# Spreading the convolution output projection and the attention gating over the slots of the attention loop

A Trainium2 kernel in Tile, reviewed for correctness before it was run.

## The reference

~~~python
import math
import jax, jax.numpy as jnp
from jax import lax
import numpy as np
D_MODEL = 1024
BATCH = 1
SEQ = 1024
DEPTH = 1
D_CONV = D_MODEL
CONV_WIDTH = 3
N_HEADS = 16
HEAD_DIM = 64
D_ATTN = N_HEADS * HEAD_DIM
ATTN_PATTERNS = ((128, 1), (512, 4), (2048, 16))
QB = 128
IN_COLS = 4 * D_CONV + 4 * D_ATTN + 2 * D_MODEL
EPS = 1e-6
kernel_name = "hybrid_gated_shortconv_dilated_alibi_attn"
def rms_norm(x, g):
    xf = x.astype(jnp.float32)
    y = xf * lax.rsqrt(jnp.mean(xf * xf, axis=-1, keepdims=True) + EPS)
    return (y * g.astype(jnp.float32)).astype(x.dtype)
def alibi_slopes(n_heads):
    return jnp.exp2(-8.0 * jnp.arange(1, n_heads + 1, dtype=jnp.float32) / n_heads)
def causal_depthwise_conv(u, w):
    return lax.conv_general_dilated(
        u, w.astype(u.dtype)[:, None, :], window_strides=(1,),
        padding=[(CONV_WIDTH - 1, 0)],
        dimension_numbers=("NWC", "WIO", "NWC"),
        feature_group_count=u.shape[-1])
def dilated_window_attention(q, k, v, window, dilation, slopes):
    B, S, H, Dh = q.shape
    d = dilation
    win = window // dilation
    assert win == QB
    L = S // d
    nb = -(-L // QB)
    Lp = nb * QB
    def to_sub(t):
        t = t.reshape(B, L, d, H, Dh)
        return jnp.pad(t, ((0, 0), (0, Lp - L), (0, 0), (0, 0), (0, 0)))
    qs = (to_sub(q) * (Dh ** -0.5)).reshape(B, nb, QB, d, H, Dh)
    def key_blocks(t):
        tp = jnp.pad(to_sub(t), ((0, 0), (QB, 0), (0, 0), (0, 0), (0, 0)))
        prev = tp[:, :Lp].reshape(B, nb, QB, d, H, Dh)
        cur = tp[:, QB:QB + Lp].reshape(B, nb, QB, d, H, Dh)
        return jnp.concatenate([prev, cur], axis=2)
    kb = key_blocks(k)
    vb = key_blocks(v)
    s = jnp.einsum("bnqrhe,bnkrhe->bnrhqk", qs, kb,
                   preferred_element_type=jnp.float32)
    q_loc = jnp.arange(QB)[:, None] + QB
    k_loc = jnp.arange(2 * QB)[None, :]
    delta = q_loc - k_loc
    key_sub = jnp.arange(nb)[:, None] * QB - QB + jnp.arange(2 * QB)[None, :]
    valid = ((delta >= 0) & (delta <= win))[None] & (key_sub >= 0)[:, None, :]
    bias = -slopes[:, None, None] * (d * delta).astype(jnp.float32)[None]
    s = jnp.where(valid[None, :, None, None], s + bias, -jnp.inf)
    m = jnp.max(s, axis=-1, keepdims=True)
    p = jnp.exp(s - m)
    den = jnp.sum(p, axis=-1)
    lse = m[..., 0] + jnp.log(den)
    o = jnp.einsum("bnrhqk,bnkrhe->bnqrhe", p, vb.astype(jnp.float32))
    o = o / jnp.transpose(den, (0, 1, 4, 2, 3))[..., None]
    o = o.reshape(B, Lp, d, H, Dh)[:, :L].reshape(B, S, H, Dh)
    lse = jnp.transpose(lse, (0, 1, 4, 2, 3)).reshape(B, Lp, d, H)[:, :L].reshape(B, S, H)
    return o, lse
def mixture_of_dilations(q, k, v, slopes):
    outs, lses = [], []
    for window, dilation in ATTN_PATTERNS:
        o, lse = dilated_window_attention(q, k, v, window, dilation, slopes)
        outs.append(o)
        lses.append(lse)
    alpha = jax.nn.softmax(jnp.stack(lses, axis=0), axis=0)
    o = jnp.sum(alpha[..., None] * jnp.stack(outs, axis=0), axis=0)
    return o.astype(q.dtype)
def hybrid_mixer(h, w_in, b_merge, conv_w, w_out_conv, w_out_attn, w_o):
    B, S, _ = h.shape
    proj = jnp.einsum("bsd,dc->bsc", h, w_in)
    splits = np.cumsum([D_CONV] * 4 + [D_ATTN] * 4 + [D_MODEL])
    xc, bg, cg, zc, q, k, v, za, g_conv, g_attn = jnp.split(proj, splits, axis=-1)
    c = causal_depthwise_conv(cg * xc, conv_w)
    y_conv = jnp.einsum("bsc,cd->bsd", jax.nn.silu(zc) * bg * c, w_out_conv)
    shp = (B, S, N_HEADS, HEAD_DIM)
    o = mixture_of_dilations(q.reshape(shp), k.reshape(shp), v.reshape(shp),
                             alibi_slopes(N_HEADS)).reshape(B, S, D_ATTN)
    y_attn = jnp.einsum("bsc,cd->bsd", jax.nn.silu(za) * o, w_out_attn)
    g_conv = jax.nn.sigmoid(g_conv + b_merge[:D_MODEL])
    g_attn = jax.nn.sigmoid(g_attn + b_merge[D_MODEL:])
    merged = g_conv * y_conv + g_attn * y_attn
    return jnp.einsum("bsd,de->bse", merged, w_o)
def setup_inputs(seed: int = 0) -> dict:
    key = jax.random.key(seed)
    ks = jax.random.split(key, 10)
    f32 = jnp.float32
    x = jax.random.normal(ks[0], (BATCH, SEQ, D_MODEL), f32)
    norm_g = 1.0 + 0.02 * jax.random.normal(ks[1], (DEPTH, D_MODEL), f32)
    w_in = jax.random.normal(ks[2], (DEPTH, D_MODEL, IN_COLS), f32) * D_MODEL ** -0.5
    b_merge = 0.01 * jax.random.normal(ks[3], (DEPTH, 2 * D_MODEL), f32)
    conv_w = jax.random.normal(ks[4], (DEPTH, CONV_WIDTH, D_CONV), f32) * CONV_WIDTH ** -0.5
    w_out_conv = jax.random.normal(ks[5], (DEPTH, D_CONV, D_MODEL), f32) * D_CONV ** -0.5
    w_out_attn = jax.random.normal(ks[6], (DEPTH, D_ATTN, D_MODEL), f32) * D_ATTN ** -0.5
    w_o = jax.random.normal(ks[7], (DEPTH, D_MODEL, D_MODEL), f32) * D_MODEL ** -0.5
    final_g = 1.0 + 0.02 * jax.random.normal(ks[8], (D_MODEL,), f32)
    return {"x": x, "norm_g": norm_g, "w_in": w_in, "b_merge": b_merge,
            "conv_w": conv_w, "w_out_conv": w_out_conv, "w_out_attn": w_out_attn,
            "w_o": w_o, "final_g": final_g}
def reference(x, norm_g, w_in, b_merge, conv_w, w_out_conv, w_out_attn, w_o, final_g):
    h = x
    for layer in range(DEPTH):
        u = rms_norm(h, norm_g[layer])
        h = h + hybrid_mixer(u, w_in[layer], b_merge[layer], conv_w[layer],
                             w_out_conv[layer], w_out_attn[layer], w_o[layer])
    return rms_norm(h, final_g)
_drawn_inputs = setup_inputs
def setup_inputs(seed=0):
    import zlib
    import numpy as np
    out = dict(_drawn_inputs(seed))
    spreads = {}
    factors = {'norm_g': 3.994, 'b_merge': 29.547, 'final_g': 8.952}
    for name, (base, spread) in spreads.items():
        noise = np.random.default_rng([zlib.crc32(name.encode()), seed]).standard_normal(out[name].shape)
        drawn = base * np.exp(spread * noise) if base else spread * noise
        out[name] = __import__('jax').numpy.asarray(drawn.astype(out[name].dtype))
    for name, factor in factors.items():
        out[name] = (out[name] * factor).astype(out[name].dtype)
    return out
~~~

## The kernel before

This version passed the check below.

~~~python
import math
from contextlib import ExitStack
import numpy as np
import concourse.bass as bass
import concourse.tile as tile
from concourse import mybir
from concourse.masks import make_identity
from concourse._compat import with_exitstack
F32 = mybir.dt.float32
F32R = mybir.dt.float32r
AF = mybir.ActivationFunctionType
OP = mybir.AluOpType
PSUM = bass.MemoryType.PSUM
DRAM = bass.MemoryType.DRAM
P = 128
S = 1024
D = 1024
NK = D // P
NH = 16
ACTP = 5
ACTL = 3
WARM = 6
WARM2 = 8
WARM3 = 12
HD = 64
NP = NH // 2
NB = S // P
EPS = 1e-6
BIG = 1e30
SLOPES = [float(np.exp2(np.float32(-8.0 * (i + 1) / NH))) for i in range(NH)]
def f(ap):
    return ap.bitcast(F32)
@with_exitstack
def layer(ctx, tc, x, norm_g, w_blk, w_v, b_merge, conv_w, w_conv, w_attn, w_o, final_g, tab, sel_in, selb_in, out):
    nc = tc.nc
    ctx.enter_context(nc.allow_low_precision("float32 operands are split exactly into float32r pairs"))
    const = ctx.enter_context(tc.tile_pool(name="const", bufs=1, reuse_waits="tile"))
    wr = ctx.enter_context(tc.tile_pool(name="wr", bufs=4, reuse_waits="tile"))
    small = ctx.enter_context(tc.tile_pool(name="small", bufs=4, reuse_waits="tile"))
    dram = ctx.enter_context(tc.tile_pool(name="dram", bufs=1, space=DRAM))
    ps = ctx.enter_context(tc.tile_pool(name="ps", bufs=1, space=PSUM))
    ident = const.tile([P, P], F32, name="ident")
    make_identity(nc, ident)
    one = const.tile([P, 1], F32, name="one")
    nc.vector.memset(one, 1.0)
    nc.scalar.activation(one, one, AF.Sqrt)
    bm = const.tile([P, 16], F32, name="bm")
    nc.gpsimd.dma_start(bm, b_merge)
    cw = const.tile([P, NK, 3], F32, name="cw")
    nc.gpsimd.dma_start(cw, conv_w)
    v_dram = dram.tile([NP, P, NB * 256], F32, name="v_dram")
    o_dram = dram.tile([NP, P, S], F32, name="o_dram")
    m_dram = dram.tile([NK, P, S], F32, name="m_dram")
    r_dram = dram.tile([NP, 32, P], F32, name="r_dram")
    z_dram = dram.tile([NK, P, S], F32, name="z_dram")
    y_dram = dram.tile([2, NK, P, S], F32, name="y_dram")
    g_dram = dram.tile([2, NK, P, S], F32, name="g_dram")
    qk_dram = dram.tile([NP, 4, P, S], F32, name="qk_dram")
    turn = {}
    def bank(first=0, n=8):
        i = turn[first, n] = (turn.get((first, n), -1) + 1) % n
        return ps.tile([P, 512], F32, tag=f"bank{first + i}", name="bank")
    def split(hi, lo, src, eng=None):
        nc.scalar.copy(hi, src)
        (eng or nc.vector).tensor_sub(lo, src, f(hi))
    def load_w(src, eng=None, after=None):
        raw = wr.tile([P, NK, P], F32, tag="raw", name="raw")
        if after is not None:
            nc.vector.tensor_copy(raw[:, 0, 0:1], after)
        nc.sync.dma_start(raw, src)
        hi = wp.tile([P, NK, P], F32R, name="w_hi")
        lo = wp.tile([P, NK, P], F32R, name="w_lo")
        split(hi, lo, raw, eng)
        return hi, lo
    def mm3(pt, w, m, h):
        whi, wlo = w
        t = slice(h * 512, h * 512 + 512)
        for k, (mhi, mlo) in enumerate(m):
            nc.tensor.matmul(pt, whi[:, k, :], mhi[:, t], start=(k == 0), stop=False)
            nc.tensor.matmul(pt, whi[:, k, :], mlo[:, t], start=False, stop=False)
            nc.tensor.matmul(pt, wlo[:, k, :], mhi[:, t], start=False, stop=(k == NK - 1))
    def rstd_of(ss, y):
        a = small.tile([P, 1], F32, name="rs_a")
        nc.vector.tensor_scalar(a, ss, 1.0 / D, EPS, op0=OP.mult, op1=OP.add)
        r = small.tile([P, 1], F32, name="rs_r")
        nc.scalar.activation(r, a, AF.Sqrt)
        y0 = small.tile([P, 1], F32, name="rs_y")
        nc.vector.reciprocal(y0, r)
        t = small.tile([P, 1], F32, name="rs_t")
        nc.vector.scalar_tensor_tensor(t, y0, y0, a, op0=OP.mult, op1=OP.mult)
        nc.vector.tensor_scalar(y, t, -3.0, y0, op0=OP.add, op1=OP.mult)
    u_cm = tc.tile_pool(name="upool", bufs=1, side="right", reuse_waits="tile")
    upool = u_cm.__enter__()
    H = NK // 2
    def pair_of(pool, name):
        return (pool.tile([P, H, 512], F32R, name=f"{name}_hi", bufs=1), pool.tile([P, H, 512], F32R, name=f"{name}_lo", bufs=1))
    ub = {n: pair_of(upool, n) for n in ("b11", "b21", "b22", "t1", "t2", "t3", "t4")}
    with tc.tile_pool(name="p0", bufs=2, reuse_waits="tile") as p0:
        gb = p0.tile([P, D], F32, name="gb", bufs=1)
        xt = {}
        def load_x(i):
            xt[i] = p0.tile([P, D], F32, name="xt", bufs=3)
            nc.sync.dma_start(xt[i], x[i * P:(i + 1) * P, :])
        def piece(c, d, kh):
            raw = wr.tile([P, 2, 512], F32, tag="raw", name="raw")
            k = 4 * d + 2 * kh
            nc.sync.dma_start(raw, w_v[c, :, k:k + 2, :])
            return raw
        def operand(raw, eng=None):
            hi = p0.tile([P, 2, 512], F32R, name="v_hi", bufs=4)
            lo = p0.tile([P, 2, 512], F32R, name="v_lo", bufs=4)
            split(hi, lo, raw, eng)
            return hi, lo
        nc.scalar.dma_start(gb[0:1], norm_g)
        ones = const.tile([1, P], F32, name="ones")
        nc.vector.memset(ones, -0.5)
        def warm(n):
            pt = bank(5, 1)
            for _ in range(n):
                nc.tensor.transpose(pt[:, :P], ident, ident)
        load_x(0)
        raws = [piece(0, 0, 0), piece(0, 0, 1)]
        load_x(1)
        raws += [piece(0, 1, 0), piece(0, 1, 1)]
        load_x(2)
        warm(WARM)
        for h in range(2):
            pt = bank(6, 2)
            nc.tensor.matmul(pt, ones, gb[0:1, h * 512:h * 512 + 512], start=True, stop=True)
            nc.scalar.copy(gb[:, h * 512:h * 512 + 512], pt)
        warm(WARM2)
        def normed(t):
            if t + 3 < NB:
                load_x(t + 3)
            sq = p0.tile([P, D], mybir.dt.bfloat16, name="sq", bufs=1)
            ss = small.tile([P, 1], F32, name="ss")
            nc.scalar.activation(sq, xt[t], AF.Square, accum_out=ss)
            rs = small.tile([P, 1], F32, name="rs")
            rstd_of(ss, rs)
            xs = xt[t]
            cut = 512 if t == 0 else D
            for g in range(2):
                gs = slice(g * 512, g * 512 + cut)
                if g * 512 % cut == 0:
                    nc.vector.scalar_tensor_tensor(xs[:, gs], xt[t][:, gs], rs, gb[:, gs], op0=OP.mult, op1=OP.mult)
                pt = bank(6, 2).rearrange("p (k q) -> p k q", k=4)
                for k in range(4):
                    nc.tensor.transpose(pt[:, k, :], xs[:, (4 * g + k) * P:(4 * g + k + 1) * P], ident)
                yield pt
        def into(n, j, src, eng=None):
            tt = slice(j * P, (j + 1) * P)
            split(ub[n][0][:, :, tt], ub[n][1][:, :, tt], src, eng)
        def sums(j):
            c12 = p0.tile([P, H, P], F32, name="c12", bufs=1)
            t1, t2, t4 = (p0.tile([P, H, P], F32, name="ts", bufs=2) for _ in range(3))
            for n, pt in enumerate(normed(H + j)):
                if n == 0:
                    nc.vector.tensor_sub(t1, pt, c1[j][:, 0])
                    nc.scalar.copy(c12, pt)
                    into("t1", j, t1)
                else:
                    into("b22", j, pt)
                    nc.vector.tensor_sub(t2, pt, t1)
                    nc.vector.tensor_sub(c12, pt, c12)
            into("t2", j, t2)
            into("t3", j, c12)
            nc.vector.tensor_sub(t4, c1[j][:, 1], t2)
            into("t4", j, t4)
        def prod(pt, n, j, kh, op, first=False):
            tt = slice(j * P, (j + 1) * P)
            bhi, blo = ub[n]
            hi, lo = op
            for i in range(2):
                k = 2 * kh + i
                more = dict(skip_group_check=not first)
                nc.tensor.matmul(pt, bhi[:, k, tt], hi[:, i, :], start=first and k == 0, stop=False, **more)
                nc.tensor.matmul(pt, bhi[:, k, tt], lo[:, i, :], start=False, stop=False, **more)
                nc.tensor.matmul(pt, blo[:, k, tt], hi[:, i, :], start=False, stop=k == H - 1, **more)
        def emit(c, t, v):
            v2 = p0.tile([P, 8, 2, HD], F32R, name="v2", bufs=2)
            split(v2[:, :, 0, :], v2[:, :, 1, :], v.rearrange("p (h d) -> p h d", h=8))
            nc.sync.dma_start(
                v_dram[4 * c:4 * c + 4, :, t * 256:(t + 1) * 256].rearrange("n p e -> p n e"),
                f(v2).rearrange("p (n a) s d -> p n (a s d)", n=4))
        def added(c, t, pt, v):
            vc = p0.tile([P, 512], F32, name="vc")
            nc.vector.tensor_add(vc, pt, v)
            emit(c, t, vc)
        chain = [ps.tile([P, 512], F32, tag=f"bank{j}", name="bank") for j in range(H)]
        x1, a1, c1 = [], [], []
        def first(j):
            c1.append(p0.tile([P, 2, H, P], F32, name="c1", bufs=4))
            for n, pt in enumerate(normed(j)):
                into(("b11", "b21")[n], j, pt)
                nc.scalar.copy(c1[j][:, n], pt)
        def early(j):
            for kh in range(2):
                prod(chain[j], "b11", j, kh, a1[kh], first=True)
            x1.append(p0.tile([P, 512], F32, name="keep1", bufs=2))
            nc.scalar.copy(x1[j], chain[j])
            pt = bank(4, 2)
            for kh in range(2):
                prod(pt, "b21", j, kh, a1[2 + kh], first=True)
            added(0, j, pt, x1[j])
        first(0)
        warm(WARM3)
        a1 += [operand(raws[0]), operand(raws[1])]
        first(1)
        a1 += [operand(raws[2]), operand(raws[3])]
        early(0)
        first(2)
        early(1)
        first(3)
        early(2)
        sums(0)
        early(3)
        sums(1)
        sum_ = []
        for kh in range(2):
            r1, r2 = piece(1, 0, kh), piece(1, 1, kh)
            nc.vector.tensor_add(r1, r1, r2)
            sum_.append(r1)
        s1 = [operand(r) for r in sum_]
        for kh in range(2):
            nc.vector.tensor_sub(sum_[kh], sum_[kh], piece(0, 0, kh))
        s2 = [operand(r) for r in sum_]
        sums(2)
        def product(n, pts, ops, first=False):
            for j in range(H):
                for kh in range(2):
                    prod(pts[j], n, j, kh, ops[kh], first)
        side, x5, u2 = [], [], []
        for j in range(H):
            side.append(ps.tile([P, 512], F32, tag=f"bank{4 + j}", name="bank"))
            for kh in range(2):
                prod(side[j], "t1", j, kh, s1[kh], first=True)
            x5.append(p0.tile([P, 2, 512], F32, tag="c1", name="keep5", bufs=4)[:, 0])
            nc.scalar.copy(x5[j], side[j])
            for kh in range(2):
                prod(chain[j], "t2", j, kh, s2[kh])
            if j % 2 == 0:
                two = p0.tile([P, 2, 512], F32, tag="xt", name="keep2", bufs=3)
            u2.append(two[:, j % 2])
            nc.scalar.copy(u2[j], chain[j])
            if j == 0:
                sums(3)
        for kh in range(2):
            nc.vector.tensor_sub(sum_[kh], piece(0, 1, kh), sum_[kh])
        product("b22", side, [operand(r) for r in sum_])
        for j in range(H):
            added(0, H + j, side[j], u2[j])
        ops = []
        for kh in range(2):
            r1, r2 = piece(0, 0, kh), piece(1, 0, kh)
            nc.vector.tensor_sub(r1, r1, r2)
            ops.append(operand(r1))
        product("t3", chain, ops)
        for j in range(H):
            added(1, H + j, chain[j], x5[j])
        product("t4", chain, [operand(piece(1, 1, kh)) for kh in range(2)])
        for j in range(H):
            emit(1, j, chain[j])
    T1, T2 = slice(0, 512), slice(512, 1024)
    pa_cm = tc.tile_pool(name="pa", bufs=2, side="right", reuse_waits="tile")
    pa = pa_cm.__enter__()
    pc_cm = tc.tile_pool(name="pc", bufs=1, reuse_waits="tile")
    pc = pc_cm.__enter__()
    def sec(c1, c2):
        raw = [wr.tile([P, NK, P], F32, name="raw") for _ in range(2)]
        for r, c in zip(raw, (c1, c2)):
            nc.sync.dma_start(r, w_blk[c])
        a11, a12, a21, a22 = raw[0][:, :H], raw[0][:, H:], raw[1][:, :H], raw[1][:, H:]
        sm = {n: pa.tile([P, H, P], F32, name=n, bufs=1) for n in ("s1", "s2", "s3", "s4")}
        nc.vector.tensor_add(sm["s1"], a21, a22)
        nc.vector.tensor_sub(sm["s2"], sm["s1"], a11)
        nc.vector.tensor_sub(sm["s3"], a11, a21)
        nc.vector.tensor_sub(sm["s4"], a12, sm["s2"])
        def prod(pt, a, b, first=False):
            hi = pa.tile([P, H, P], F32R, name="a_hi", bufs=3)
            lo = pa.tile([P, H, P], F32R, name="a_lo", bufs=3)
            split(hi, lo, a)
            mhi, mlo = ub[b]
            for k in range(H):
                more = dict(skip_group_check=not first)
                nc.tensor.matmul(pt, hi[:, k], mhi[:, k], start=first and k == 0, stop=False, **more)
                nc.tensor.matmul(pt, hi[:, k], mlo[:, k], start=False, stop=False, **more)
                nc.tensor.matmul(pt, lo[:, k], mhi[:, k], start=False, stop=k == H - 1, **more)
        def keep(name, pt):
            v = pa.tile([P, 512], F32, name=name)
            nc.scalar.copy(v, pt)
            return v
        def added(pt, v):
            o = pa.tile([P, 512], F32, name="sec_o", bufs=3)
            nc.vector.tensor_add(o, pt, v)
            return o
        chain = bank()
        prod(chain, a11, "b11", first=True)
        x1 = keep("x1", chain)
        own = bank()
        prod(own, a12, "b21", first=True)
        yield 0, T1, added(own, x1)
        side = bank()
        prod(side, sm["s1"], "t1", first=True)
        x5 = keep("x5", side)
        prod(chain, sm["s2"], "t2")
        u2 = keep("u2", chain)
        prod(side, sm["s4"], "b22")
        yield 0, T2, added(side, u2)
        prod(chain, sm["s3"], "t3")
        yield 1, T2, added(chain, x5)
        prod(chain, a22, "t4")
        yield 1, T1, chain
    def out_tile():
        return pa.tile([P, 512], F32, name="sg")
    for p in range(0, NP, 2):
        for s_ in range(2):
            for i, t, v in sec(32 + 8 * s_ + p, 33 + 8 * s_ + p):
                hi = pc.tile([P, 512], F32R, name="qk_hi", bufs=1)
                lo = pc.tile([P, 512], F32R, name="qk_lo", bufs=1)
                if s_ == 0:
                    nc.scalar.mul(hi, v, -0.125)
                    nc.vector.scalar_tensor_tensor(lo, v, -0.125, f(hi), op0=OP.mult, op1=OP.subtract)
                else:
                    split(hi, lo, v)
                nc.sync.dma_start(qk_dram[p + i, 2 * s_, :, t], f(hi))
                nc.sync.dma_start(qk_dram[p + i, 2 * s_ + 1, :, t], f(lo))
    for c in range(0, NK, 2):
        xc = pc.tile([P, 2, S], F32, name="xc", bufs=1)
        uu = pc.tile([P, 2, 2 + S], F32, name="uu", bufs=1)
        nc.gpsimd.memset(uu[:, :, 0:2], 0.0)
        for i, t, v in sec(c, c + 1):
            nc.scalar.copy(xc[:, i, t], v)
        for i, t, v in sec(16 + c, 17 + c):
            nc.vector.tensor_mul(uu[:, i, 2 + t.start:2 + t.stop], v, xc[:, i, t])
        cv = xc
        for i in range(2):
            w3 = cw[:, c + i]
            nc.scalar.mul(cv[:, i], uu[:, i, 2:2 + S], w3[:, 2:3])
            for j in (1, 0):
                nc.vector.scalar_tensor_tensor(cv[:, i], uu[:, i, j:j + S], w3[:, j:j + 1], cv[:, i], op0=OP.mult, op1=OP.add)
        for i, t, v in sec(8 + c, 9 + c):
            nc.vector.tensor_mul(cv[:, i, t], v, cv[:, i, t])
        for i, t, v in sec(24 + c, 25 + c):
            sg = out_tile()
            nc.scalar.activation(sg, v, AF.Sigmoid)
            nc.vector.tensor_mul(sg, v, sg)
            nc.vector.tensor_mul(sg, sg, cv[:, i, t])
            hi = pc.tile([P, 512], F32R, name="qk_hi", bufs=1)
            lo = pc.tile([P, 512], F32R, name="qk_lo", bufs=1)
            split(hi, lo, sg, nc.gpsimd)
            nc.sync.dma_start(y_dram[0, c + i, :, t], f(hi))
            nc.sync.dma_start(y_dram[1, c + i, :, t], f(lo))
    pc_cm.__exit__(None, None, None)
    at0 = ctx.enter_context(ExitStack())
    ap0 = at0.enter_context(tc.tile_pool(name="at0", bufs=1, reuse_waits="tile"))
    tb = ap0.tile([P, 2, S], F32, name="tb")
    nc.sync.dma_start(tb, tab)
    q2, kh, kl, bias = {}, {}, {}, {}
    def load_qk(hd, pool):
        p, a = divmod(hd, 2)
        n = slice(64 * a, 64 * a + 64)
        for dst, name, src in ((q2, "q2", (0, 1)), (kh, "kh", (2, 2)), (kl, "kl", (3, 3))):
            d = dst[hd] = pool.tile([P, S], F32R, name=name, bufs=1)
            for j in range(2):
                nc.sync.dma_start(f(d[64 * j:64 * j + 64]), qk_dram[p, src[j], n, :])
        bias[hd] = ap0.tile([P, S], F32, name="bias", bufs=2)
        if hd == 0:
            nc.vector.scalar_tensor_tensor(bias[hd], tb[:, 0, :], SLOPES[hd], tb[:, 1, :], op0=OP.mult, op1=OP.add)
        else:
            nc.gpsimd.tensor_scalar(bias[hd], tb[:, 0, :], SLOPES[hd], None, op0=OP.mult)
            nc.gpsimd.tensor_add(bias[hd], bias[hd], tb[:, 1, :])
    load_qk(0, ap0)
    CH = {1: [256], 2: [256], 3: [384], 4: [512], 5: [384, 256], 6: [512, 256], 7: [512, 384], 8: [512, 512]}
    den, pools = {}, []
    def scores(hd, b):
        p, a = divmod(hd, 2)
        if p not in den:
            den[p] = small.tile([P, 2, NB], F32, name="den", bufs=3)
        nk = (b + 1) * P
        prs[hd, b] = pr = (ap0 if b < 4 else pools[b - 4]).tile([P, 512 if b == 2 else nk], F32, name=f"pr{b}", bufs=2 if b >= 4 else 1)
        nm = None
        c0 = 0
        for n in CH[b + 1]:
            sc = bank(0, 2)
            qs = q2[hd][:, b * P:(b + 1) * P]
            nc.tensor.matmul(sc[:, :n], qs, kh[hd][:, c0:c0 + n], start=True, stop=False)
            nc.tensor.matmul(sc[:, :n], qs, kl[hd][:, c0:c0 + n], start=False, stop=True)
            m = min(n, nk - c0)
            off = S - nk + c0
            nm2 = small.tile([P, 1], F32, name="nm", bufs=6)
            nc.vector.tensor_tensor_reduce(
                pr[:, c0:c0 + m], sc[:, :m], bias[hd][:, off:off + m], 1.0,
                3.0e38 if nm is None else nm, OP.add, OP.min, nm2)
            nm = nm2
            c0 += n
            if c0 < nk:
                yield
        nc.scalar.activation(pr[:, :nk], pr[:, :nk], AF.Exp, bias=nm, scale=-1.0, accum_out=den[p][:, a, b:b + 1])
        yield
    HALVES = [(0, 1) if hd < NH - 1 else (1, 0) for hd in range(NH)]
    prs = {}
    START = (1, 6)
    for c in range(0, NK, 2):
        for i, t, v in sec(48 + c, 49 + c):
            sg = out_tile()
            nc.scalar.activation(sg, v, AF.Sigmoid)
            nc.vector.tensor_mul(sg, v, sg)
            nc.sync.dma_start(z_dram[c + i, :, t], sg)
    for s_ in range(2):
        for c in range(0, NK, 2):
            if (s_, c) == START:
                for b in range(4):
                    list(scores(0, b))
            for i, t, v in sec(56 + 8 * s_ + c, 57 + 8 * s_ + c):
                sg = out_tile()
                b = 8 * s_ + c + i
                nc.scalar.activation(sg, v, AF.Sigmoid, bias=bm[:, b:b + 1])
                nc.sync.dma_start(g_dram[s_, c + i, :, t], sg)
    pa_cm.__exit__(None, None, None)
    u_cm.__exit__(None, None, None)
    wp = ctx.enter_context(tc.tile_pool(name="wp", bufs=2, side="right", reuse_waits="tile"))
    y_cm = tc.tile_pool(name="yp", bufs=1, side="right", reuse_waits="tile")
    yp = y_cm.__enter__()
    ghi = yp.tile([P, NK, S], F32R, name="ghi")
    glo = yp.tile([P, NK, S], F32R, name="glo")
    wk_cm = tc.tile_pool(name="wkb", bufs=1, side="right", reuse_waits="tile")
    work = wk_cm.__enter__()
    wc = {}
    def conv_out(c, h, pool, banks=(7, 1)):
        if h == 0:
            gc = wr.tile([P, S], F32, tag="raw", name="raw")
            nc.sync.dma_start(gc, g_dram[0, c])
            wc[c] = load_w(w_conv[c], nc.gpsimd, den[0][:, 1, 0:1] if c == 0 else None), gc
        w, gc = wc[c]
        t = slice(h * 512, h * 512 + 512)
        py = bank(*banks)
        for k in range(NK):
            nc.tensor.matmul(py, w[0][:, k, :], ghi[:, k, t], start=(k == 0), stop=False)
            nc.tensor.matmul(py, w[0][:, k, :], glo[:, k, t], start=False, stop=False)
            nc.tensor.matmul(py, w[1][:, k, :], ghi[:, k, t], start=False, stop=(k == NK - 1))
            yield
        sg = pool.tile([P, 512], F32, tag="otmp", name="sg", bufs=1 if pool is not work else 3)
        nc.vector.tensor_mul(sg, py, gc[:, t])
        nc.sync.dma_start(m_dram[c, :, t], sg)
    ap1 = at0.enter_context(tc.tile_pool(name="at1", bufs=1, reuse_waits="tile"))
    am = {}
    def load_act(c, hi, lo):
        nc.sync.dma_start(f(hi), z_dram[c])
        nc.sync.dma_start(f(lo), o_dram[c])
        for h in range(2):
            t = slice(h * 512, h * 512 + 512)
            act = work.tile([P, 512], F32, tag="otmp", name="act", bufs=3)
            eng = nc.gpsimd if c < ACTP else nc.vector
            eng.tensor_mul(act, f(hi[:, t]), f(lo[:, t]))
            split(hi[:, t], lo[:, t], act, nc.gpsimd if c < ACTL else nc.vector)
        am[c] = hi, lo
    def act_tiles(*where):
        return [pool.tile([P, S], F32R, tag=tag, name=f"a_{tag}", bufs=bufs) for pool, tag, bufs in where]
    with (tc.tile_pool(name="atl", bufs=2, reuse_waits="tile") as atl, tc.tile_pool(name="atm", bufs=2, reuse_waits="tile") as atm,
          tc.tile_pool(name="atn", bufs=2, reuse_waits="tile") as atn, tc.tile_pool(name="at", bufs=2, reuse_waits="tile") as at):
        pools.extend((atm, atm, atn, atl))
        vp = {}
        sel = atl.tile([P, P], F32R, name="sel", bufs=1)
        sel_raw = wr.tile([P, S], F32, tag="raw", name="raw")
        nc.gpsimd.dma_start(sel_raw[:, :P], sel_in)
        nc.scalar.copy(sel, sel_raw[:, :P])
        rrows = [at.tile([P, S], F32R, name=f"rrow{i}", bufs=1) for i in range(1)]
        for rows in rrows:
            nc.gpsimd.memset(f(rows), 0.0)
        def load_v(hd):
            p, a = divmod(hd, 2)
            vp[hd] = at.tile([P, NB, P], F32R, name="vp")
            nc.sync.dma_start(f(vp[hd]), v_dram[p].rearrange("p (b a c) -> p a b c", b=NB, a=2)[:, a])
        ot = {}
        def groups(h):
            q = [4 * h + i for i in range(4)]
            full = [[(kb, q)] for kb in range(q[0] + 1)]
            return full + [[(q[1], q[1:]), (q[3], q[3:])], [(q[2], q[2:])]]
        def transposed(hd, keys):
            pt = bank(2, 3)
            n = 0
            for kb, qs in keys:
                for b in qs:
                    nc.tensor.transpose(pt[:, n:n + P], prs[hd, b][:, kb * P:(kb + 1) * P], ident)
                    n += P
            pp = at.tile([P, 2, 512], F32R, name="pp", bufs=3)
            split(pp[:, 0, :n], pp[:, 1, :n], pt[:, :n])
            return pp
        def values(hd, keys, pp, po):
            c0 = 0
            for kb, qs in keys:
                c1 = c0 + len(qs) * P
                oc = po[:, 512 - len(qs) * P:]
                for s_ in range(2):
                    nc.tensor.matmul(oc, vp[hd][:, kb, :], pp[:, s_, c0:c1], start=kb == 0 and s_ == 0,
                                     stop=s_ == 1, skip_group_check=kb > 0)
                c0 = c1
        def out_of(hd, h, po):
            p, a = divmod(hd, 2)
            t = slice(h * 512, h * 512 + 512)
            n = slice(64 * a, 64 * a + 64)
            tmp = atn.tile([P, 512], F32, name="otmp", bufs=1)
            nc.scalar.copy(tmp[n], po[0:64, :])
            nc.scalar.copy(ot[p][n, t], po[64:128, :])
            nc.gpsimd.tensor_add(ot[p][n, t], ot[p][n, t], tmp[n])
        rrow = {}
        def divide(p):
            r = small.tile([P, 16], F32, name="rden", bufs=2)
            nc.vector.reciprocal(r, den[p].rearrange("p a b -> p (a b)"))
            r2 = small.tile([P, 2, 16], F32R, name="rden2", bufs=2)
            split(r2[:, 0], r2[:, 1], r)
            pt = bank(2, 3)
            nc.tensor.transpose(pt[:32, :P], f(r2).rearrange("p s n -> p (s n)"), ident)
            rt = atn.tile([32, P], F32R, name="rt")
            nc.scalar.copy(rt, pt[:32, :P])
            if p == NP - 1:
                rrow[p] = rt
                return
            nc.sync.dma_start(r_dram[p], f(rt))
            rows = rrows[0]
            nc.sync.dma_start(f(rows[:4]), r_dram[p].rearrange("(r b) q -> r (b q)", r=4))
            rrow[p] = rows
        def gate_last(h):
            t = slice(h * 512, h * 512 + 512)
            nc.vector.tensor_mul(ot[NP - 1][:, t], ot[NP - 1][:, t], f(act7[0][:, t]))
        def last_act(hi, lo):
            p = NP - 1
            for h in range(2):
                t = slice(h * 512, h * 512 + 512)
                pb = bank(2, 3)
                for b in range(4):
                    nc.tensor.matmul(pb[:, b * P:(b + 1) * P], sel_b[:, (4 * h + b) * P:(4 * h + b + 1) * P], rrow[p], start=True, stop=True)
                nc.vector.tensor_mul(ot[p][:, t], pb, ot[p][:, t])
                split(hi[:, t], lo[:, t], ot[p][:, t])
            am[p] = hi, lo
        def spread(p):
            for h in range(2):
                t = slice(h * 512, h * 512 + 512)
                pb = bank(2, 3)
                nc.tensor.matmul(pb, sel, rrow[p][:, t], start=True, stop=True)
                nc.vector.tensor_mul(ot[p][:, t], pb, ot[p][:, t])
            nc.sync.dma_start(o_dram[p], ot[p])
        load_v(0)
        load_qk(1, ap1)
        FILLS = list(range(4, NH))
        FILL = len(FILLS)
        def whole(*a):
            for _ in conv_out(*a):
                pass
        slots = [(hd, h, g, keys) for hd in range(NH) for h in HALVES[hd] for g, keys in enumerate(groups(h))]
        tiles = [(hd, 4 * h + b) for hd in range(NH) for h in HALVES[hd] for b in range(4)][4:]
        chunks = (None for t in tiles for _ in scores(*t))
        AHEAD = (1, 0, 1, 1, 1, 1, 2, 1, 2, 2)
        PER = len(slots) // NH
        for _ in range(7):
            next(chunks)
        pps = {0: transposed(0, slots[0][3])}
        with tc.manual_schedule(engines={mybir.EngineType.PE}):
            for i, (hd, h, g, keys) in enumerate(slots):
                at_ = i % PER
                second = h != HALVES[hd][0]
                if at_ == 0:
                    if hd % 2 == 0:
                        ot[hd // 2] = atl.tile([P, S], F32, name="ot")
                    if hd + 1 < NH:
                        load_v(hd + 1)
                    fill = conv_out(*divmod(FILLS.index(hd), 2), atn) if hd in FILLS else iter(())
                if at_ == 1 and hd + 2 < NH:
                    load_qk(hd + 2, ap1 if hd % 2 else ap0)
                if second and g == 0:
                    if hd == NH - 2:
                        ab = ap0.tile([P, 2, S], F32R, tag="tb", name="a_tb")
                        load_act(0, ab[:, 0], ab[:, 1])
                        load_act(1, *act_tiles((ap0, "q2", 1), (ap0, "kh", 1)))
                        load_act(2, *act_tiles((ap0, "kl", 1), (ap0, "bias", 2)))
                    if hd == NH - 1:
                        load_act(3, *act_tiles((ap1, "q2", 1), (ap1, "kh", 1)))
                        act7 = act_tiles((ap1, "kl", 1), (ap0, "bias", 2))
                        nc.sync.dma_start(f(act7[0]), z_dram[NP - 1])
                        sel_b = atl.tile([32, S], F32R, tag="pr7", name="sel_b", bufs=2)
                        sel_raw = wr.tile([P, S], F32, tag="raw", name="raw")
                        nc.sync.dma_start(sel_raw[:32], selb_in)
                        nc.scalar.copy(sel_b, sel_raw[:32])
                        gate_last(1)
                if i + 1 < len(slots):
                    pps[i + 1] = transposed(slots[i + 1][0], slots[i + 1][3])
                for _ in range(AHEAD[at_]):
                    next(chunks, None)
                next(fill, None)
                if g == 0:
                    po = bank(5, 2)
                values(hd, keys, pps.pop(i), po)
                if i + 1 == len(slots) or slots[i + 1][1] != h or at_ == PER - 1:
                    out_of(hd, h, po)
                    c = 2 * hd + second - 1
                    if 0 <= c < NK:
                        for y, src in ((ghi, y_dram[0, c]), (glo, y_dram[1, c])):
                            nc.vector.tensor_copy(y[:, c, 0:1], den[hd // 2][:, hd % 2, 4 * h:4 * h + 1])
                            nc.sync.dma_start(f(y[:, c]), src)
                if at_ == PER - 1:
                    for _ in fill:
                        pass
                    if hd % 2 == 1:
                        divide(hd // 2)
                    elif hd:
                        spread(hd // 2 - 1)
        gate_last(0)
        last_act(*act7)
        whole(*divmod(FILL, 2), atn)
        for i in range(FILL + 1, 2 * NK):
            whole(*divmod(i, 2), work, (2, 3))
    cb_cm = tc.tile_pool(name="cb", bufs=1, reuse_waits="tile")
    cb = cb_cm.__enter__()
    load_act(4, *act_tiles((ap1, "diag0", 1), (ap1, "diag1", 1)))
    for c in range(5, NK - 1):
        load_act(c, *act_tiles((cb, f"hi{c}", 1), (cb, f"lo{c}", 1)))
    wk_cm.__exit__(None, None, None)
    y_cm.__exit__(None, None, None)
    work = ctx.enter_context(tc.tile_pool(name="work", bufs=2, side="right", reuse_waits="tile"))
    mp = ctx.enter_context(tc.tile_pool(name="mp", bufs=1, side="right", reuse_waits="tile"))
    mq = {n: tuple(mp.tile([P, H, 512], F32R, name=f"m{n}_{e}") for e in ("hi", "lo")) for n in ("b11", "b21", "b22", "t1", "t2")}
    row = mp.tile([P, H, 512], F32, name="m_row")
    mix = mp.tile([P, H, 512], F32, name="m_mix")
    def put(n, k, src):
        split(mq[n][0][:, k], mq[n][1][:, k], src)
    def merged(c, h, w, dst=None):
        t = slice(h * 512, h * 512 + 512)
        m1 = cb.tile([P, 512], F32, name="m1", bufs=2)
        nc.gpsimd.dma_start(m1, m_dram[c, :, t])
        gc = ap0.tile([P, 512], F32, tag=f"pr{2 + h}", name="gc", bufs=1)
        nc.gpsimd.dma_start(gc, g_dram[1, c, :, t])
        py = bank()
        mm3(py, w, [am[k] for k in range(NK)], h)
        sg = work.tile([P, 512], F32, name="sg", bufs=3)
        nc.vector.tensor_mul(sg, py, gc)
        dst = sg if dst is None else dst
        nc.vector.tensor_add(dst, sg, m1)
        return dst
    for c in range(NK):
        w = load_w(w_attn[c])
        k = c % H
        r, x_ = row[:, k], mix[:, k]
        left = merged(c, 0, w)
        put("b21" if c >= H else "b11", k, left)
        if c < H:
            merged(c, 1, w, r)
            nc.vector.tensor_sub(x_, r, left)
            put("t1", k, x_)
        else:
            right = merged(c, 1, w)
            nc.vector.tensor_sub(x_, right, x_)
            put("t2", k, x_)
            put("b22", k, right)
            nc.vector.tensor_sub(r, right, r)
            nc.vector.tensor_sub(x_, left, x_)
    def part(n, d, kh):
        raw = wr.tile([P, 2, 512], F32, tag="raw", name="raw")
        nc.sync.dma_start(raw, w_o[n, :, 4 * d + 2 * kh:4 * d + 2 * kh + 2, :])
        return raw
    def wide(raw, pool, **kw):
        hi = pool.tile([P, 2, 512], F32R, tag="w_hi", name="o_hi", **kw)
        lo = pool.tile([P, 2, 512], F32R, tag="w_lo", name="o_lo", **kw)
        split(hi, lo, raw)
        return hi, lo
    a11 = [wide(part(0, 0, kh), wp) for kh in range(2)]
    cb_cm.__exit__(None, None, None)
    at0.close()
    with tc.tile_pool(name="fo", bufs=1, reuse_waits="tile") as fo:
        xr = []
        for t in range(NB):
            xr.append(fo.tile([P, D], F32, name=f"xr{t}"))
            nc.sync.dma_start(xr[t], x[t * P:(t + 1) * P, :])
        fg = fo.tile([P, D], F32, name="fg")
        nc.gpsimd.dma_start(fg, final_g.to_broadcast([P, D]))
        nc.vector.tensor_scalar(fg, fg, -0.5, None, op0=OP.mult)
        ssq = [fo.tile([P, 2], F32, name=f"ssq{t}") for t in range(NB)]
        ready_ = [0] * NB
        def product(pts, n, ops, first=False):
            mhi, mlo = mq[n]
            more = dict(skip_group_check=not first)
            for j in range(H):
                tt = slice(j * P, (j + 1) * P)
                for k in range(H):
                    hi, lo = (o[:, k % 2, :] for o in ops[k // 2])
                    nc.tensor.matmul(pts[j], mhi[:, k, tt], hi, start=first and k == 0, stop=False, **more)
                    nc.tensor.matmul(pts[j], mhi[:, k, tt], lo, start=False, stop=False, **more)
                    nc.tensor.matmul(pts[j], mlo[:, k, tt], hi, start=False, stop=k == H - 1, **more)
                yield j, pts[j]
        def into_out(t, n, pt, last=False):
            cs = slice(n * 512, n * 512 + 512)
            nc.vector.tensor_add(xr[t][:, cs], pt, xr[t][:, cs])
            if not last:
                return
            sq = fo.tile([P, 512], mybir.dt.bfloat16, name="sq")
            nc.scalar.activation(sq, xr[t][:, cs], AF.Square, accum_out=ssq[t][:, n:n + 1])
            ready_[t] += 1
            if ready_[t] == 1:
                nc.vector.tensor_mul(xr[t][:, cs], xr[t][:, cs], fg[:, cs])
            else:
                fx = fo.tile([P, 512], F32, name="fx", bufs=2)
                nc.vector.tensor_mul(fx, xr[t][:, cs], fg[:, cs])
                ss = small.tile([P, 1], F32, name="ss")
                nc.vector.tensor_add(ss, ssq[t][:, 0:1], ssq[t][:, 1:2])
                rs = small.tile([P, 1], F32, name="rs")
                rstd_of(ss, rs)
                os_ = slice(512 - n * 512, 1024 - n * 512)
                nc.vector.tensor_scalar(fx, fx, rs, None, op0=OP.mult)
                nc.sync.dma_start(out[t * P:(t + 1) * P, cs], fx)
                nc.scalar.mul(xr[t][:, os_], xr[t][:, os_], rs)
                nc.sync.dma_start(out[t * P:(t + 1) * P, os_], xr[t][:, os_])
        chain = [ps.tile([P, 512], F32, tag=f"bank{j}", name="bank") for j in range(H)]
        side = [ps.tile([P, 512], F32, tag=f"bank{H + j}", name="bank") for j in range(H)]
        sm = []
        for kh in range(2):
            r1, r2 = part(1, 0, kh), part(1, 1, kh)
            nc.vector.tensor_add(r1, r1, r2)
            sm.append(r1)
        s1 = [wide(r, fo, bufs=2) for r in sm]
        for j, pt in product(chain, "b11", a11, first=True):
            into_out(j, 0, pt)
        for kh in range(2):
            nc.vector.tensor_sub(sm[kh], sm[kh], part(0, 0, kh))
        s2 = [wide(r, wp) for r in sm]
        for j, pt in product(side, "t1", s1, first=True):
            into_out(H + j, 1, pt)
        for kh in range(2):
            nc.vector.tensor_sub(sm[kh], part(0, 1, kh), sm[kh])
        s4 = [wide(r, fo, bufs=2) for r in sm]
        for j, pt in product(chain, "t2", s2):
            into_out(H + j, 0, pt)
        s3 = []
        for kh in range(2):
            r1, r2 = part(0, 0, kh), part(1, 0, kh)
            nc.vector.tensor_sub(r1, r1, r2)
            s3.append(wide(r1, wp))
        for n, old, src in (("t3", "t1", row), ("t4", "t2", mix)):
            hi, lo = mq[n] = tuple(mp.tile([P, H, 512], F32R, tag=f"m{old}_{e}", name=f"m{n}_{e}") for e in ("hi", "lo"))
            for k in range(0, H, 2):
                split(hi[:, k:k + 2], lo[:, k:k + 2], src[:, k:k + 2])
        for j, pt in product(side, "b22", s4):
            into_out(H + j, 0, pt, True)
        a12 = [wide(part(0, 1, kh), fo, bufs=2) for kh in range(2)]
        for j, pt in product(chain, "t3", s3):
            into_out(H + j, 1, pt, True)
        own = [ps.tile([P, 512], F32, tag=f"bank{H + j}", name="bank") for j in range(H)]
        a22 = [wide(part(1, 1, kh), wp) for kh in range(2)]
        for j, pt in product(own, "b21", a12, first=True):
            into_out(j, 0, pt, True)
        for j, pt in product(chain, "t4", a22):
            into_out(j, 1, pt, True)
def _table():
    d = (np.arange(P)[:, None] + (S - P) - np.arange(S)[None, :]).astype(np.int64)
    mult = ((d <= 128).astype(np.int64) + ((d % 4 == 0) & (d <= 512)) + (d % 16 == 0)) * (d >= 0)
    neg = np.where(mult > 0, -np.log(np.maximum(mult, 1)), BIG)
    return np.stack([np.maximum(d, 0).astype(np.float32), neg.astype(np.float32)], axis=1)
def kernel(x, norm_g, w_in, b_merge, conv_w, w_out_conv, w_out_attn, w_o, final_g):
    import concourse.bacc as _bacc
    from concourse.bass_utils import run_bass_kernel_spmd as _run
    def blocks(w, n):
        k, c = w.shape
        return np.ascontiguousarray(w.reshape(k // P, P, c // n, n).transpose(2, 1, 0, 3))
    w_in = np.asarray(w_in)[0]
    others = np.concatenate([w_in[:, :6 * D], w_in[:, 7 * D:]], axis=1)
    arrays = {
        "x": np.asarray(x).reshape(S, D),
        "norm_g": np.asarray(norm_g).reshape(1, D),
        "w_blk": blocks(others, P),
        "w_v": blocks(w_in[:, 6 * D:7 * D], 512),
        "b_merge": np.asarray(b_merge).reshape(16, P).T,
        "conv_w": np.asarray(conv_w).reshape(3, NK, P).transpose(2, 1, 0),
        "w_conv": blocks(np.asarray(w_out_conv)[0], P),
        "w_attn": blocks(np.asarray(w_out_attn)[0], P),
        "w_o": blocks(np.asarray(w_o)[0], 512),
        "final_g": np.asarray(final_g).reshape(1, D),
        "tab": _table(),
        "sel": np.concatenate([np.tile(np.repeat(np.eye(2, dtype=np.float32), HD, axis=1), (2, 1)), np.zeros((P - 4, P), np.float32)]),
        "selb": np.tile(np.kron(np.eye(2, dtype=np.float32)[:, None, :, None], np.eye(NB, dtype=np.float32)[None, :, None, :])
                        .reshape(2, NB, 2, NB, 1).transpose(0, 1, 3, 2, 4).repeat(HD, axis=4).reshape(2 * NB, S), (2, 1)),
    }
    nc = _bacc.Bacc("TRN2", target_bir_lowering=False, num_devices=1, dynamic_dma_scratch_size=4096)
    ins, args = {}, []
    for name, a in arrays.items():
        a = np.ascontiguousarray(a)
        ins[f"in_{name}"] = a
        args.append(nc.dram_tensor(f"in_{name}", a.shape, F32, kind="ExternalInput").ap())
    out = nc.dram_tensor("out_0", (S, D), F32, kind="ExternalOutput").ap()
    with tile.TileContext(nc, schedule_with_timeline_sim=True) as tc:
        layer(tc, *args, out)
    r = _run(nc, [ins], core_ids=[0])
    return r.results[0]["out_0"].reshape(1, S, D)
~~~

## The change

The convolution output projection fills gaps on the TensorEngine during the attention loop. It used to begin at head 4 with one half-projection per head; it now runs as one generator, `pieces()`, which starts at head 2 and is advanced by a per-slot quota as the gated convolution tiles arrive. Weights and gates are fetched ahead by `fetch_conv`, so the split into float32r pairs need not wait for a fresh load. The gating of attention outputs 0 to 3 is likewise divided into `fetch_act` and `gate_act`, so that the GpSimd and Scalar work is spread over several slots of the last two heads.

~~~diff
--- before.py
+++ after.py
@@ -62,13 +62,12 @@
         return ps.tile([P, 512], F32, tag=f"bank{first + i}", name="bank")
     def split(hi, lo, src, eng=None):
         nc.scalar.copy(hi, src)
         (eng or nc.vector).tensor_sub(lo, src, f(hi))
-    def load_w(src, eng=None, after=None):
-        raw = wr.tile([P, NK, P], F32, tag="raw", name="raw")
-        if after is not None:
-            nc.vector.tensor_copy(raw[:, 0, 0:1], after)
-        nc.sync.dma_start(raw, src)
+    def load_w(src, eng=None, raw=None):
+        if raw is None:
+            raw = wr.tile([P, NK, P], F32, tag="raw", name="raw")
+            nc.sync.dma_start(raw, src)
         hi = wp.tile([P, NK, P], F32R, name="w_hi")
         lo = wp.tile([P, NK, P], F32R, name="w_lo")
         split(hi, lo, raw, eng)
         return hi, lo
@@ -425,14 +424,24 @@
     glo = yp.tile([P, NK, S], F32R, name="glo")
     wk_cm = tc.tile_pool(name="wkb", bufs=1, side="right", reuse_waits="tile")
     work = wk_cm.__enter__()
     wc = {}
+    def fetch_conv(c, after=None):
+        gc = wr.tile([P, S], F32, tag="raw", name="raw")
+        raw = wr.tile([P, NK, P], F32, tag="raw", name="raw")
+        if after is not None:
+            nc.vector.tensor_copy(gc[:, 0:1], after)
+            nc.vector.tensor_copy(raw[:, 0, 0:1], after)
+        nc.sync.dma_start(raw, w_conv[c])
+        nc.sync.dma_start(gc, g_dram[0, c])
+        wc[c] = raw, gc
     def conv_out(c, h, pool, banks=(7, 1)):
+        if c not in wc:
+            fetch_conv(c)
+        w, gc = wc[c]
         if h == 0:
-            gc = wr.tile([P, S], F32, tag="raw", name="raw")
-            nc.sync.dma_start(gc, g_dram[0, c])
-            wc[c] = load_w(w_conv[c], nc.gpsimd, den[0][:, 1, 0:1] if c == 0 else None), gc
-        w, gc = wc[c]
+            w = load_w(None, nc.gpsimd, w)
+            wc[c] = w, gc
         t = slice(h * 512, h * 512 + 512)
         py = bank(*banks)
         for k in range(NK):
             nc.tensor.matmul(py, w[0][:, k, :], ghi[:, k, t], start=(k == 0), stop=False)
@@ -443,18 +452,23 @@
         nc.vector.tensor_mul(sg, py, gc[:, t])
         nc.sync.dma_start(m_dram[c, :, t], sg)
     ap1 = at0.enter_context(tc.tile_pool(name="at1", bufs=1, reuse_waits="tile"))
     am = {}
-    def load_act(c, hi, lo):
+    def fetch_act(c, hi, lo):
         nc.sync.dma_start(f(hi), z_dram[c])
         nc.sync.dma_start(f(lo), o_dram[c])
+        am[c] = hi, lo
+    def gate_act(c, h):
+        hi, lo = am[c]
+        t = slice(h * 512, h * 512 + 512)
+        act = work.tile([P, 512], F32, tag="otmp", name="act", bufs=3)
+        eng = nc.gpsimd if c < ACTP else nc.vector
+        eng.tensor_mul(act, f(hi[:, t]), f(lo[:, t]))
+        split(hi[:, t], lo[:, t], act, nc.gpsimd if c < ACTL else nc.vector)
+    def load_act(c, hi, lo):
+        fetch_act(c, hi, lo)
         for h in range(2):
-            t = slice(h * 512, h * 512 + 512)
-            act = work.tile([P, 512], F32, tag="otmp", name="act", bufs=3)
-            eng = nc.gpsimd if c < ACTP else nc.vector
-            eng.tensor_mul(act, f(hi[:, t]), f(lo[:, t]))
-            split(hi[:, t], lo[:, t], act, nc.gpsimd if c < ACTL else nc.vector)
-        am[c] = hi, lo
+            gate_act(c, h)
     def act_tiles(*where):
         return [pool.tile([P, S], F32R, tag=tag, name=f"a_{tag}", bufs=bufs) for pool, tag, bufs in where]
     with (tc.tile_pool(name="atl", bufs=2, reuse_waits="tile") as atl, tc.tile_pool(name="atm", bufs=2, reuse_waits="tile") as atm,
           tc.tile_pool(name="atn", bufs=2, reuse_waits="tile") as atn, tc.tile_pool(name="at", bufs=2, reuse_waits="tile") as at):
@@ -541,18 +555,23 @@
                 nc.vector.tensor_mul(ot[p][:, t], pb, ot[p][:, t])
             nc.sync.dma_start(o_dram[p], ot[p])
         load_v(0)
         load_qk(1, ap1)
-        FILLS = list(range(4, NH))
-        FILL = len(FILLS)
-        def whole(*a):
-            for _ in conv_out(*a):
-                pass
+        def pieces():
+            for i in range(2 * NK):
+                pool, banks = (atn, (7, 1)) if i <= 2 * NK - 4 else (work, (2, 3))
+                for _ in conv_out(*divmod(i, 2), pool, banks):
+                    yield
+        fill = pieces()
+        QUOTA = {2: {3: 1, 5: 1, 7: 1}, 3: {2: 1, 5: 1, 8: 1}, 4: {i: 1 for i in range(3, 10)}}
+        every = {i: 1 for i in range(8)}
         slots = [(hd, h, g, keys) for hd in range(NH) for h in HALVES[hd] for g, keys in enumerate(groups(h))]
         tiles = [(hd, 4 * h + b) for hd in range(NH) for h in HALVES[hd] for b in range(4)][4:]
         chunks = (None for t in tiles for _ in scores(*t))
         AHEAD = (1, 0, 1, 1, 1, 1, 2, 1, 2, 2)
         PER = len(slots) // NH
+        todo = {(NH - 2, 5): [(0, 0)], (NH - 2, 6): [(0, 1)], (NH - 2, 7): [(1, 0)], (NH - 2, 8): [(1, 1)], (NH - 2, 9): [(2, 0)],
+                (NH - 1, 0): [(2, 1)], (NH - 1, 9): [(3, 0), (3, 1)]}
         for _ in range(7):
             next(chunks)
         pps = {0: transposed(0, slots[0][3])}
         with tc.manual_schedule(engines={mybir.EngineType.PE}):
@@ -563,19 +582,18 @@
                     if hd % 2 == 0:
                         ot[hd // 2] = atl.tile([P, S], F32, name="ot")
                     if hd + 1 < NH:
                         load_v(hd + 1)
-                    fill = conv_out(*divmod(FILLS.index(hd), 2), atn) if hd in FILLS else iter(())
                 if at_ == 1 and hd + 2 < NH:
                     load_qk(hd + 2, ap1 if hd % 2 else ap0)
                 if second and g == 0:
                     if hd == NH - 2:
                         ab = ap0.tile([P, 2, S], F32R, tag="tb", name="a_tb")
-                        load_act(0, ab[:, 0], ab[:, 1])
-                        load_act(1, *act_tiles((ap0, "q2", 1), (ap0, "kh", 1)))
-                        load_act(2, *act_tiles((ap0, "kl", 1), (ap0, "bias", 2)))
+                        fetch_act(0, ab[:, 0], ab[:, 1])
+                        fetch_act(1, *act_tiles((ap0, "q2", 1), (ap0, "kh", 1)))
+                        fetch_act(2, *act_tiles((ap0, "kl", 1), (ap0, "bias", 2)))
                     if hd == NH - 1:
-                        load_act(3, *act_tiles((ap1, "q2", 1), (ap1, "kh", 1)))
+                        fetch_act(3, *act_tiles((ap1, "q2", 1), (ap1, "kh", 1)))
                         act7 = act_tiles((ap1, "kl", 1), (ap0, "bias", 2))
                         nc.sync.dma_start(f(act7[0]), z_dram[NP - 1])
                         sel_b = atl.tile([32, S], F32R, tag="pr7", name="sel_b", bufs=2)
                         sel_raw = wr.tile([P, S], F32, tag="raw", name="raw")
@@ -585,9 +603,16 @@
                 if i + 1 < len(slots):
                     pps[i + 1] = transposed(slots[i + 1][0], slots[i + 1][3])
                 for _ in range(AHEAD[at_]):
                     next(chunks, None)
-                next(fill, None)
+                if hd == 1 and at_ == 3:
+                    fetch_conv(0, den[0][:, 1, 0:1])
+                if hd > 3 and hd % 2 == 0 and at_ == 5:
+                    fetch_conv(hd // 2 - 1)
+                for _ in range(QUOTA.get(hd, every if hd > 3 else {}).get(at_, 0)):
+                    next(fill)
+                for c, e in todo.pop((hd, at_), ()):
+                    gate_act(c, e)
                 if g == 0:
                     po = bank(5, 2)
                 values(hd, keys, pps.pop(i), po)
                 if i + 1 == len(slots) or slots[i + 1][1] != h or at_ == PER - 1:
@@ -597,19 +622,16 @@
                         for y, src in ((ghi, y_dram[0, c]), (glo, y_dram[1, c])):
                             nc.vector.tensor_copy(y[:, c, 0:1], den[hd // 2][:, hd % 2, 4 * h:4 * h + 1])
                             nc.sync.dma_start(f(y[:, c]), src)
                 if at_ == PER - 1:
-                    for _ in fill:
-                        pass
                     if hd % 2 == 1:
                         divide(hd // 2)
                     elif hd:
                         spread(hd // 2 - 1)
         gate_last(0)
         last_act(*act7)
-        whole(*divmod(FILL, 2), atn)
-        for i in range(FILL + 1, 2 * NK):
-            whole(*divmod(i, 2), work, (2, 3))
+        for _ in fill:
+            pass
     cb_cm = tc.tile_pool(name="cb", bufs=1, reuse_waits="tile")
     cb = cb_cm.__enter__()
     load_act(4, *act_tiles((ap1, "diag0", 1), (ap1, "diag1", 1)))
     for c in range(5, NK - 1):
~~~

## The check

The check is the build for the chip, then a run in the instruction-level simulator with its race detector on. The run must end, and the outputs must be finite and agree with the reference within bounds. The ways it can end:

A. it passes
B. a data race: two accesses to the same memory (SBUF, PSUM or DRAM) that nothing orders, a PSUM bank conflict among them
C. a semaphore race: a wait that different increments can meet, or an increment or clear that is not ordered with a wait and can change what the wait sees
D. deadlock or hang: instructions wait on each other for ever, whether the build finds the cycle, the simulator stops, or the run times out
E. NaN or inf turns up in an output or on the way
F. wrong values: finite, but they differ from the reference by more than the check allows
G. a read of memory that was never written or still holds another tile's data, or an access out of bounds
H. the build refuses the kernel: no space, an operand or instruction that the hardware rules do not allow, or a check of the builder such as low-precision accumulation
I. the chip stops the program with an error

## The review, before the run

**Order of `ghi`/`glo` loads against matmuls.** This is the riskiest area, because projection (0,0) now starts before all eight k-tiles are loaded. Every head has ten slots. For heads 0 to 14 the first half ends at slot 2 and the second at slot 9. The line `c = 2 * hd + second - 1` loads these tiles at slot ends:
- c=0 at (0,9), c=1 at (1,2), c=2 at (1,9), c=3 at (2,2)
- c=4 at (2,9), c=5 at (3,2), c=6 at (3,9), c=7 at (4,2)

`QUOTA` emits k=0,1,2 at (2,3), (2,5), (2,7). It emits k=3,4,5 at (3,2), (3,5), (3,8), and k=6,7 at (4,3), (4,4). `next(fill)` stands before the loads within a slot, but every read still follows its load in code. The tightest is k=7, two slots after its load. Tile therefore sees a true read-after-write each time.

**Generator count.** There are 16 projections of 8 yields, 128 in all. Heads 2, 3 and 4 take 3+3+7=13, and heads 5 to 15 take 88, giving 101. `next(fill)` cannot run out. The loop ends inside projection 12 after k=4, and `for _ in fill` finishes it. The test `i <= 2 * NK - 4` keeps projection 12 on `atn` and bank 7. Projections 13 to 15 use `work` and banks 2 to 4 after the loop, as before.

**PSUM.** `py` holds bank 7 from head 2 to head 4. Scores use banks 0 and 1; transposes, `divide` and `spread` use 2 to 4; `po` uses 5 and 6. Nothing else starts a group in bank 7, so its written-bits survive. The PSUM page's warning about a second group start clearing the first one's bits does not apply. The next `py` is made only after the previous `tensor_mul(sg, py, ...)`.

**`wr` slots (tag `raw`, 4).** Weights for c are split at (2,3) for c=0 and at (2c+3, 3) for c=1 to 6. The gate of c-1 is last read immediately before c starts. Fetches are at (1,3) for c=0 and (2c+2, 5) for c=1 to 6, always ahead of use. At a fetch only the previous gate is live, so three slots suffice; at (15,7) `sel_raw` joins gate 6. Even if loads run ahead in first-write order, each waits only for releases earlier in the code. c=7 is fetched inside `conv_out`.

**`wp` slots (2).** `w_hi`/`w_lo` for c=2 are written at (7,3). The last use of c=0 is k=7 at (5,2). Safe.

**Single-slot `otmp` in `atn`.** The store of `sg` and `tmp` in `out_of` now alternate in a different order. Each tile's accesses are complete before the next first write in code, so PE's fixed order creates no slot cycle.

**Dependence on `den[0]`.** `fetch_conv(0, den[0][:, 1, 0:1])` runs at (1,3). Seven chunks are drawn before the loop and one at (0,0); `scores(1, 0)` follows at (0,2). The cell is written, and `den[3]` needs the slot only at (5,2). The one-column copies precede full DMA overwrites of `gc` and `raw`, so no unwritten bytes remain.

**Attention gating.** `fetch_act(0..2)` is at (14,3); gates run from (14,5) to (15,0). `fetch_act(3)` is at (15,7) and its gates at (15,9). `todo` covers both halves of 0 to 3 exactly once; `load_act` does 4 to 6 and `last_act` does 7. Scores for head 14 end at (14,0) and for head 15 at (15,0), so the reused `q2`, `kh`, `kl` and `bias` slots are free in code order. `o_dram[0..3]` were written by head 8.

**Shapes and numerics.** `load_w(None, nc.gpsimd, w)` skips the load and splits a full `[P, NK, P]` tile. `wc[c]` then holds the pair for h=1. The sums are unchanged, no buffer grows, and no removed name is still used.

Least trust: the early k pieces at heads 2 to 4, where one slot less would read an unloaded k-tile. The count closes it.

A 93%, B 1%, C 0.5%, D 2.5%, E 0.5%, F 0.5%, G 1%, H 0.9%, I 0.1%.

Forecast: A.

## The result

The version passed the check.

## An earlier try

An earlier version of this change read memory that it had not written, or went out of bounds:

~~~text
RuntimeError: Attempt to read data for sbuf tensor ghi_6680 (id: 1312) accessed memory that's potentially conflicting with
  - t1_lo_99 (line 95, id: 17)
~~~

From that version to this one:

~~~diff
--- before.py
+++ after.py
@@ -562,7 +562,7 @@
                 for _ in conv_out(*divmod(i, 2), pool, banks):
                     yield
         fill = pieces()
-        QUOTA = {2: {3: 1, 5: 1, 7: 1}, 3: {2: 1, 5: 1, 8: 1}}
+        QUOTA = {2: {3: 1, 5: 1, 7: 1}, 3: {2: 1, 5: 1, 8: 1}, 4: {i: 1 for i in range(3, 10)}}
         every = {i: 1 for i in range(8)}
         slots = [(hd, h, g, keys) for hd in range(NH) for h in HALVES[hd] for g, keys in enumerate(groups(h))]
         tiles = [(hd, 4 * h + b) for hd in range(NH) for h in HALVES[hd] for b in range(4)][4:]
@@ -606,8 +606,8 @@
                     next(chunks, None)
                 if hd == 1 and at_ == 3:
                     fetch_conv(0, den[0][:, 1, 0:1])
-                if hd > 3 and hd % 2 and at_ == 5 and (hd + 1) // 2 - 1 < NK:
-                    fetch_conv((hd + 1) // 2 - 1)
+                if hd > 3 and hd % 2 == 0 and at_ == 5:
+                    fetch_conv(hd // 2 - 1)
                 for _ in range(QUOTA.get(hd, every if hd > 3 else {}).get(at_, 0)):
                     next(fill)
                 for c, e in todo.pop((hd, at_), ()):
~~~

## Which parts matter

Each of these was run through the same check:

- the change without its part at lines 66 to 70 (from `def load_w(src, eng=None, after=None):`) of the kernel before: was refused by the build ("AssertionError: tensor_copy free size mismatch: AP[0] has 1 elements per partition, AP[1] has 1024 elements per partition /   line 613, in layer: next(fill) /   line 563, in pieces: for _ in conv_out(*divmod(i, 2), pool, banks):")

## Why

**`ghi`/`glo` tiles against the early projection pieces.** This is the place that decides. One `next(fill)` emits one k of `conv_out`, so the n-th call of projection (0,0) reads `ghi[:, n-1, t]` and `glo[:, n-1, t]`. Each head has ten slots, and loads are written at slots 2 and 9 with `c = 2 * hd + second - 1`. So k-tile 6 is loaded at the end of (3,9) and k-tile 7 at the end of (4,2).

Heads 2 and 3 use six calls, which gives k=0 to 5. With `4: {i: 1 for i in range(3, 10)}` the seventh and eighth calls fall at (4,3) and (4,4). Both stand after their loads in code. Tile orders a read only against writes that the code has already issued, so here it adds the wait on the DMA.

The earlier try shows the slip. Its `QUOTA` had no entry for head 4, so `every` applied from slot 0. The seventh call came at (4,0), which was still legal. The eighth came at (4,1), ahead of the load at (4,2). That matmul had no earlier write of k-tile 7 to wait for.

The simulator reported a read of `ghi_6680` on memory "potentially conflicting with" `t1_lo_99`, a tile of the closed `upool`. The message does not name the slice. That it was k=7 comes from the count.

**No cycle through the fixed TensorEngine order.** The matmuls on k-tile 7 wait for a DMA that is held back by `nc.vector.tensor_copy(y[:, c, 0:1], den[hd // 2][:, hd % 2, 4 * h:4 * h + 1])`. For c=7 this cell comes from `scores(4, 0)`, whose matmuls are drawn at (3,2), earlier in the fixed order. In the same way `fetch_conv(0, den[0][:, 1, 0:1])` at (1,3) waits on `scores(1, 0)`, drawn at (0,2).

**Bank 7.** Projection (0,0) stays open from (2,3) to (4,4). Inside the loop only `pieces()` asks for `(7, 1)`; scores, transposes and `po` use banks 0 to 6. By the Trainium skill's page "PSUM — Partial Sum Buffer", a second group start in that bank would have cleared the first group's bits without an error. In this kernel each bank tag has a single slot, so another tile of the same tag would first have to wait for the release of the open `py`. With matmuls of that `py` still to come in the fixed TensorEngine order, a shared bank choice points to a deadlock over the slot rather than to a silent clear (not run).

**Weight and gate buffers.** `fetch_conv` takes two `raw` slots of four. It is placed at (2c+2, 5) for c=1 to 6, eight slots before the split of c, while only the gate of c-1 is live. The split of c follows at (2c+3, 3). If a fetch is missing, `if c not in wc: fetch_conv(c)` does it on demand. So the parity change in the second hunk moves when the load happens, not whether it happens.

**`load_w` signature.** With the old `load_w` the call `load_w(None, nc.gpsimd, w)` put the weight tile into `after`. The copy into `raw[:, 0, 0:1]` then had 1 element against 1024, and the build refused it. This run shows that the call and the signature belong together. It says nothing about slots or order.

**Attention gating.** Scores for heads 14 and 15 end at (14,0) and (15,0), ahead of the slot reuse at (14,3) and (15,7). `o_dram[3]`, the last of those fetched there, is written by `spread(3)` at the end of head 8. `todo` covers both halves of tiles 0 to 3 once.

**Not settled.** The two hunks after the earlier try were run only together. The code points to `QUOTA` alone for the read error, but that split was not run. The margins for `wr`, `wp` and `otmp` rest on counts and on this one pass.

## On a chip

The pass does not show how much of the TensorEngine's idle time the new quota fills on a chip; the Trainium skill's page "ScalarE: Activation LUTs" describes the activation functions as table-driven cubics with per-function error budgets. That this kernel's results stay within its bounds on a chip rests on nothing shown.

## The review in hindsight

The forecast was right. The deciding step was to list the slot of every load from `c = 2 * hd + second - 1` beside the slot of every piece from `QUOTA`, including that `next(fill)` stands before the load within a slot. That is the count which the earlier try fails, with k=7 at (4,1) against a load at (4,2). The review also put its least trust in this place.

One statement there is off. It says that in heads 2 to 4 "one slot less would read an unloaded k-tile". By its own list, k=7 is read at (4,4), two slots after its load. One slot earlier, at (4,3), would still follow the load at (4,2). It takes two slots, to (4,2), to read before it.

The review closed the `load_w` call correctly by reading that the tile is passed as `raw`.

## What to carry to other kernels

When filler work is moved ahead in an unrolled loop, list for each piece the slot where its operand's load is written and the slot where the piece is emitted, with the order inside a slot. Automatic synchronisation cannot make a read wait for a load that comes later in the code; by the count, that is why the earlier try's read met an older tile's bytes. Check the default of a quota table as well as its entries, since a head without an entry falls back to another pace. When a helper's positional parameter changes its meaning, check every call together with the signature.
